# A change to a kernel

A Trainium2 kernel in raw Bass. Each change is traced through the code before it is run; then its result is given, and at the end why.

## The inputs

From the reference program:

~~~python
D_MODEL = 1024
BATCH = 1
SEQ = 256
DEPTH = 1
MEM_LEN = 256
MEM_HEADS = 4
MEM_HEAD_DIM = D_MODEL // MEM_HEADS
A_HEADS = 8
A_HEAD_DIM = 64
A_WIDTH = A_HEADS * A_HEAD_DIM
MOBA_BLOCK = 256
MOBA_TOPK = 3
B_HEADS = 4
B_QK_DIM = 64
B_V_DIM = 2 * B_QK_DIM
B_QK_WIDTH = B_HEADS * 2 * B_QK_DIM
B_WIDTH = B_HEADS * B_V_DIM
MIX_WIDTH = A_WIDTH + B_WIDTH
IN_WIDTH = 3 * A_WIDTH + 2 * B_QK_WIDTH + B_WIDTH
IN_SPLITS = [A_WIDTH, 2 * A_WIDTH, 3 * A_WIDTH, 3 * A_WIDTH + B_QK_WIDTH, 3 * A_WIDTH + 2 * B_QK_WIDTH]
N_ATT_HEADS = A_HEADS + B_HEADS
REL_BUCKETS = 32
REL_MAX_DIST = 128
D_FF = -(-8 * D_MODEL // (3 * 256)) * 256
Q_BLOCK = 128
EPS = 1e-6
NEG_INF = -1e30
DEPTH_2 = 2
HEAD_DIM = 64
ATTN_Q_HEADS = 8
ATTN_KV_HEADS = 2
ATTN_GROUP = ATTN_Q_HEADS // ATTN_KV_HEADS
WINDOW = 128
ATTN_BLOCK = 128
ROPE_THETA = 10000.0
ATTN_WIDTH = ATTN_Q_HEADS * HEAD_DIM
KV_WIDTH = ATTN_KV_HEADS * HEAD_DIM
CONV_WIDTH = D_MODEL // 2
SHORT_CONV_K = 3
GLA_HEADS = 4
def setup_inputs(seed=0):
    out = dict(first_inputs(seed))
    for name, value in second_inputs(seed + 1).items():
        if name != "x":
            out[name + "_2"] = value
    return out
def setup_inputs(seed=0):
    import zlib
    import numpy as np
    out = dict(_drawn_inputs(seed))
    spreads = {}
    factors = {'moba_out_g': 3.037,
     'diff_subln_g': 3.437,
     'cross_norm_g': 8.0,
     'mem_norm_g': 8.0,
     'ffn_norm_g': 3.022,
     'ffn_conv_b_2': 3.083,
     'ple_norm_2': 5.677,
     'hy_q_norm_2': 8.0,
     'hy_k_norm_2': 8.0,
     'gla_gate_bias_2': 2.961,
     'gla_o_norm_2': 3.019,
     'hy_sinks_2': 6.493}
    for name, (base, spread) in spreads.items():
        noise = np.random.default_rng([zlib.crc32(name.encode()), seed]).standard_normal(out[name].shape)
        drawn = base * np.exp(spread * noise) if base else spread * noise
        out[name] = __import__('jax').numpy.asarray(drawn.astype(out[name].dtype))
    for name, factor in factors.items():
        out[name] = (out[name] * factor).astype(out[name].dtype)
    return out
~~~

## The kernel

This version passes the check below. Parts that the changes do not touch are left out, as marked.

~~~python
from contextlib import ExitStack
import math
import numpy as np
import concourse.bass as bass
from concourse import mybir
F32 = mybir.dt.float32
F32R = mybir.dt.float32r
I32 = mybir.dt.int32
U8 = mybir.dt.uint8
ALU = mybir.AluOpType
ACT = mybir.ActivationFunctionType
AX_X = mybir.AxisListType.X
P = 128
# ... lines 14 to 19 left out
U = 3
# ... lines 21 to 31 left out
LEVELS = (64, 32, 16, 8, 4, 2, 1)
# ... lines 33 to 47 left out
PHASES = [("w_in", 12, 0), ("w_ck", 4, 0), ("w_out", 4, 0), ("w_cq", 4, 0), ("w_cv", 4, 0), ("w_co", 4, 0),
          ("up0", FT, 0), ("down0", FT // 2, 1), ("hy_in", 9, 0), ("hy_out", 4, 0), ("up1", FT, 0),
          ("down1", FT // 2, 1), ("proj1", 1, 1), ("gate1", 4, 0), ("gla_in", 12, 0), ("gla_out", 4, 0),
# ... lines 51 to 60 left out
class Counts:
    def __init__(self, engine):
        self.engine, self.taken, self.sent = engine, {}, {}
        self.per_turn = {}
    def next(self, sem, events=1):
        self.taken[sem] = self.taken.get(sem, 0) + events
        return self.taken[sem]
    def one(self, sem):
        self.sent[sem] = self.sent.get(sem, 0) + 1
        return 1
    def each(self, n, body, peel=3, ahead_of_loop=None):
# ... lines 72 to 80 left out
        if turns:
            start = [(d, s, v, v - before.get((id(d), s), 0)) for d, s, v in counts() if s not in self.per_turn]
# ... lines 83 to 99 left out
def program(nc, io, out):
    with ExitStack() as stack:
# ... lines 102 to 126 left out
        level_mask = sb("level_mask", [len(LEVELS) + 1, P], U8)
# ... lines 128 to 147 left out
        H = place["at"]
        H_SIZE = 52 * 1024
        TR = H + H_SIZE
        assert TR + 20 * 1024 <= nc.sbuf_usable_end, (TR + 20 * 1024, nc.sbuf_usable_end)
        KB = 1024
# ... lines 153 to 207 left out
        gla = at("gla", H, [24, T])
# ... lines 209 to 211 left out
        level_mask_f = at("level_mask_f", H + 38 * KB, [(len(LEVELS) + 1) * P])
        gla_e = at("gla_e", H + 42 * KB, [4, T])
        gla_w = [at("gla_w0", H + 46 * KB, [4, T]), at("gla_w1", TR + 8 * KB, [4, T])]
        gla_lr = at("gla_lr", H + 50 * KB, [T])
        gla_o = at("gla_o", TR, [8, T])
        gla_z = at("gla_z", TR + 12 * KB, [4, T])
# ... lines 218 to 245 left out
        lr_hi_done, lr_split, o_squared = sem("lr_hi_done"), sem("lr_split"), sem("o_squared")
        lr_ready, logit_done, soft_done, decay_done, expo_done, level_ready, gla_scores_done, silu_done = (
            sem(s) for s in ("lr_ready", "logit_done", "soft_done", "decay_done", "expo_done", "level_ready",
                             "gla_scores_done", "silu_done"))
        got_x = [sem(f"got_x{i}") for i in range(KT // 2)]
        got_const, got_par, got_conv, got_mem, got_bias, got_small, got_rope, got_p, got_gla = (sem(s) for s in (
            "got_const", "got_par", "got_conv", "got_mem", "got_bias", "got_small", "got_rope", "got_p", "got_gla"))
        bias_stored, masked_row, out_stored = sem("bias_stored"), sem("masked_row"), sem("out_stored")
        cleared = sem("cleared")
        act_own, dve_own, pool_own = sem("act_own"), sem("dve_own"), sem("pool_own")
        def pcol(name, i=0):
            if not isinstance(name, str):
                return name[:, i:i + 1]
            c = PCOL[name] + i
            return par[:, c:c + 1]
        def reused(n):
            return not isinstance(n, int) or n >= U
        def over(ap, n):
            return ap.unsqueeze(1).broadcast_to([P, n, ap.shape[-1]])
        def along(ap, n):
            return ap.unsqueeze(2).broadcast_to([P, ap.shape[-1], n])
        def flat(ap):
            return ap.rearrange("p a t -> p (a t)")
        def tile_at(ap, j):
            return flat(ap)[:, bass.ds(j * T, T)]
        def as_tiles(ap, width=T):
            return ap.rearrange("p (f t) -> p f t", t=width)
        def pair_at(ap, j):
            return as_tiles(flat(ap)[:, bass.ds(j * 2 * T, 2 * T)])
        def right_halves(ap, n):
            return ap.rearrange("p (b x t) -> p b x t", x=2, t=n)[:, :, 1, :]
        def maps_of(b, t):
            return range(b % 2 + 4 * (b // 2), 4 * (b // 2) + (4 if t else 8), 2)
        restart = flat(gla_w[0])
        def head_squares(b):
            return sq[:, b, :] if b < 2 else flat(gla_w[1])[:, (b - 2) * 2 * T:(b - 1) * 2 * T]
        block = stack.enter_context(nc.Block())
        @block.sync
        def _(sp):
            count = Counts(sp)
            def load(c, slot):
                if reused(c):
                    sp.wait_ge(lo_dve, c - (U - 1))
                    sp.wait_ge(lo_pool, c - (U - 1))
                sp.dma_start(raw[:, slot, :], io["weights"][bass.ds(c, 1)].rearrange("o p c -> p (o c)")).then_inc(loaded[slot], 16)
            def stream(first, last):
                count.each(last - first, lambda i, im: load(i + first, (im + first) % U))
            sp.dma_start(par[:, 0:N_PARAM], io["par"][:, 0:N_PARAM]).then_inc(got_par, 16)
            for i in range(KT // 2):
                sp.dma_start(x[:, 2 * i:2 * i + 2, :], io["x_t"][:, 2 * i:2 * i + 2, :]).then_inc(got_x[i], 16)
                if i < 2:
                    half = slice(i * CHUNK // 2, (i + 1) * CHUNK // 2)
                    sp.dma_start(raw[:, 0, half], io["weights"][0][:, half]).then_inc((first_half_loaded, loaded[0])[i], 16)
            sp.dma_start(const[:], io["const"]).then_inc(got_const, 16)
            load(1, 1)
            load(2, 2)
            sp.dma_start(onehot[0:N_BUCKETS + 1, :], io["onehot"]).then_inc(got_small, 16)
            sp.dma_start(table[0:N_BUCKETS, :], io["rel_bias_table"]).then_inc(got_small, 16)
            lambdas = io["diff_lambda"].rearrange("l a b -> (l a b)").partition_broadcast(P)
            sp.dma_start(lam_in[:].rearrange("p a b -> p (a b)"), lambdas).then_inc(got_small, 16)
            sp.dma_start(sinks[:], io["hy_sinks_2"].rearrange("l h -> (l h)").partition_broadcast(P)).then_inc(got_small, 16)
# ... lines 307 to 318 left out
            stream(7, FIRST["up0"] + U)
            sp.dma_start(par[:, CONV_COL:N_PCOLS], io["par"][:, CONV_COL:N_PCOLS]).then_inc(got_conv, 16)
            sp.dma_start(rope_i[:], io["positions_2"].rearrange("b s -> (b s)").partition_broadcast(P)).then_inc(got_rope, 16)
            stream(FIRST["up0"] + U, FIRST["down1"])
            sp.dma_start(p_in[:], io["p_t"][0]).then_inc(got_p, 16)
            stream(FIRST["down1"], FIRST["gla_in"])
# ... lines 325 to 327 left out
            stream(FIRST["gla_in"], FIRST["down2"])
            sp.dma_start(p_in[:], io["p_t"][1]).then_inc(got_p, 16)
            stream(FIRST["down2"], CHUNKS)
            for i in range(KT // 2):
                sp.wait_ge(x_gated, KT // 2 + i + 1)
                sp.dma_start(out[:, 2 * i:2 * i + 2, :], x[:, 2 * i:2 * i + 2, :]).then_inc(out_stored, 16)
            sp.wait_ge(out_stored, 16 * (KT // 2))
        @block.tensor
        def _(pe):
            count = Counts(pe)
            due = {}
            free_at = {}
            def acquire(b):
                if b in free_at:
                    pe.wait_ge(*free_at[b])
            def fill(b, last, full, drained):
                if last is not None:
                    last.then_inc(full, 1)
                due[drained] = due.get(drained, 0) + 1
                free_at[b] = (drained, due[drained])
                return free_at[b]
            def mm(out, lhsT, rhs, start=True, stop=True):
                return pe.matmul(out, lhsT, rhs, start=start, stop=stop, skip_group_check=True)
            def turn(out, src, n=P):
                return pe.transpose(out, src, ident[0:n, 0:n])
            def chunk(name, j, jm, moving, fresh=False):
                c, n = j + FIRST[name], j + FIRST_OUT[name]
                slot, bank = (FIRST[name] + jm) % U, G[(FIRST_OUT[name] + jm) % U]
                halves = isinstance(c, int) and c == 0
                if halves:
                    pe.wait_ge(first_half_lo, 1)
                else:
                    pe.wait_ge(lo_dve, c + 1)
                    pe.wait_ge(lo_pool, c + 1)
                if reused(n):
                    pe.wait_ge(evicted, n - (U - 1))
                for k in range(KT):
                    if halves and k == KT // 2:
                        pe.wait_ge(lo_dve, 1)
                        pe.wait_ge(lo_pool, 1)
                    if fresh:
                        pe.wait_ge(x_split, count.next(x_split))
                    for f in range(2):
                        cols = slice(k * 2 * P + f * P, k * 2 * P + (f + 1) * P)
                        to = bank[:, f * T:(f + 1) * T]
                        mm(to, w_hi[:, slot, cols], moving[0][:, k, :], k == 0 and f == 0, False)
                        mm(to, w_hi[:, slot, cols], moving[1][:, k, :], False, False)
                        last = mm(to, w_lo[:, slot, cols], moving[0][:, k, :], False, k == KT - 1)
                last.then_inc(chunk_done, 1)
            def chunk_tokens(name, j, jm, x_parts):
                c, n = j + FIRST[name], j + FIRST_OUT[name]
                slot, bank = (FIRST[name] + jm) % U, G[(FIRST_OUT[name] + jm) % U]
                pe.wait_ge(lo_dve, c + 1)
                pe.wait_ge(lo_pool, c + 1)
                pe.wait_ge(evicted, n - (U - 1))
                for k in range(KT):
                    for t in range(TT):
                        to, cols = bank[:, t * 2 * P:(t + 1) * 2 * P], slice(k * 2 * P, (k + 1) * 2 * P)
                        x_hi, x_lo = (part[:, k, t * P:(t + 1) * P] for part in x_parts)
                        mm(to, x_hi, w_hi[:, slot, cols], k == 0 and t == 0, False)
                        mm(to, x_hi, w_lo[:, slot, cols], False, False)
                        last = mm(to, x_lo, w_hi[:, slot, cols], False, k == KT - 1)
                last.then_inc(chunk_done, 1)
            def turn_scale(scale, evictions):
                pe.wait_ge(evicted, evictions)
# ... lines 393 to 396 left out
            def chunk_k(name, j, jm, moving, k0):
                c, slot = j + FIRST[name], (FIRST[name] + jm) % U
                first = isinstance(j, int) and j == 0
                final = isinstance(j, int) and j == COUNT[name] - 1
# ... lines 401 to 422 left out
            def outputs(name, moving):
                def body(j, jm):
                    fresh = isinstance(j, int) and j == 0
# ... lines 426 to 446 left out
            def score_tiles(q, key, q0, t):
                keys = (t + 1) * P
                for b in range(4 if t else 2):
                    acquire(b)
                    for i, m in enumerate(maps_of(b, t)):
                        half = slice((m % 2) * 64, (m % 2) * 64 + 64)
                        last = mm(D[b][:, i * keys:(i + 1) * keys], q[half, q0 + m // 2, t * P:(t + 1) * P], key(m)[half, 0:keys])
# ... lines 454 to 548 left out
            def ffn(layer, moving):
                outputs(f"up{layer}", moving)
# ... lines 551 to 603 left out
            embedding(1, B)
            def gla_chunk(j):
                if 4 <= j < 8:
                    chunk_tokens("gla_in", j, j % U, A)
                else:
                    chunk("gla_in", j, j % U, A, fresh=j == 0)
            gla_chunk(0)
            norm_sum()
            pe.wait_ge(lr_split, count.next(lr_split))
            acquire(0)
            for k in range(KT):
                mm(D[0][0:16, 0:T], gla_wlr_hi[:, k, :], A[0][:, k, :], k == 0, False)
                mm(D[0][0:16, 0:T], gla_wlr_hi[:, k, :], A[1][:, k, :], False, False)
                last = mm(D[0][0:16, 0:T], gla_wlr_lo[:, k, :], A[0][:, k, :], False, k == KT - 1)
            fill(0, last, full_dve, lr_ready)
            gla_chunk(1)
            pe.wait_ge(lr_ready, count.next(lr_ready))
            for b in (1, 2):
                acquire(b)
                for f in range(2):
                    h = 2 * (b - 1) + f
                    last = mm(D[b][:, f * T:(f + 1) * T], gla_up[0:16, h * P:(h + 1) * P], gla_lr[0:16, :])
                fill(b, last, full_dve, drained_dve)
            gla_chunk(2)
            turn_scale(rstd, FIRST_OUT["gla_in"] + 1)
            gla_chunk(3)
            def gla_level(i):
                if i == 0:
                    pe.wait_ge(evicted, FIRST_OUT["gla_in"] + 4)
                else:
                    pe.wait_ge(level_ready, count.next(level_ready))
                for t in range(TT):
                    b = (2 * i + t) % 4
                    cols = slice(t * P, (t + 1) * P)
                    acquire(b)
                    for h in range(4):
                        if i == 0:
                            last = mm(D[b][:, h * P:(h + 1) * P], gla[:, 4 + h, cols], gla[:, h, cols])
                        else:
                            k = gla_w[i % 2][:, h, cols]
                            last = mm(D[b][:, h * P // 2:(h + 1) * P // 2], k, right_halves(k, LEVELS[i - 1]))
                    fill(b, last, full_dve, drained_dve)
            gla_chunk(4)
            gla_level(0)
            gla_chunk(5)
            for i in range(1, len(LEVELS) + 1):
                gla_level(i)
                if i % 2:
                    gla_chunk(6 + i // 2)
            pe.wait_ge(level_ready, count.next(level_ready))
            acquire(0)
            for h in range(4):
                last = mm(D[0][:, h * P:(h + 1) * P], gla_w[0][:, h, 0:P], gla_w[0][:, h, P:2 * P])
            fill(0, last, full_dve, gla_scores_done)
            pe.wait_ge(evicted, FIRST_OUT["gla_in"] + 8)
            pe.wait_ge(gla_scores_done, count.next(gla_scores_done))
            for b in range(4):
                acquire(b)
                for f in range(2):
                    v = slice((2 * b + f) * P, (2 * b + f + 1) * P)
                    to = D[b][:, f * T:(f + 1) * T]
                    mm(to[:, 0:P], gla_v[:, 0, v], gla_s[:, 0, b, :], f == 0, True)
                    mm(to[:, P:T], gla_v[:, 0, v], gla_s[:, 2, b, :], False, False)
                    last = mm(to[:, P:T], gla_v[:, 1, v], gla_s[:, 1, b, :], False, True)
                fill(b, last, full_act, drained_act)
            for pair in range(2):
                acquire(pair)
                for i in range(2):
                    pe.wait_ge(o_squared, count.next(o_squared))
                    for f in range(2):
                        last = mm(D[pair][:, i * T:(i + 1) * T], ones, head_squares(2 * pair + i)[:, f * T:(f + 1) * T],
                                  f == 0 and i == 0, f == 1)
                fill(pair, last, full_dve, mean_done)
            gla_chunk(10)
            gla_chunk(11)
            for j in range(COUNT["gla_out"]):
                chunk("gla_out", j, j % U, B, fresh=j == 0)
            ffn(2, A)
            embedding(2, B)
        @block.scalar
        def _(act):
# ... lines 685 to 688 left out
            def split_hi(c, slot):
                if isinstance(c, int) and c >= CHUNKS:
                    return
                act.wait_ge(loaded[slot], count.next(loaded[slot], 16))
                if reused(c):
                    act.wait_ge(chunk_done, c - (U - 1))
                fn(w_hi[:, slot, :], raw[:, slot, :]).then_inc(hi_done, 1)
            def ahead(name, j, jm):
                split_hi(j + (FIRST[name] + AHEAD), (FIRST[name] + jm + AHEAD) % U)
# ... lines 698 to 708 left out
            def squares(i, src, sums=sq_sum, ring=sq, gain=None):
# ... lines 710 to 712 left out
                if gain is None:
                    last = fn(to, flat(src[:, 2 * i:2 * i + 2, :]), ACT.Square)
# ... lines 715 to 735 left out
            def weigh_values(heads, per_bank, probs_t, att, after):
                for step in range(heads + 1):
                    if step < heads:
                        from_bank(probs_t[:, step % 4, 0:3 * P], D[step % 2][:, 0:3 * P])
                    if step >= 1 and (step - 1) % per_bank == per_bank - 1:
                        i = (step - 1) // per_bank
                        from_bank(flat(att[:, 2 * i:2 * i + 2, :]), D[2 + i][:])
                        act.wait_ge(drained_act, count.sent[drained_act])
                        after(i)
            def square_of(att):
                def after(i):
                    fn(sq[:, i, :], flat(att[:, 2 * i:2 * i + 2, :]), ACT.Square).then_inc(sq_for_pe, 1)
# ... lines 748 to 826 left out
            def gated_body(j, jm):
                ahead("up0", j, jm)
                if isinstance(j, int) and j == 0:
# ... lines 830 to 832 left out
                if not isinstance(j, int) or j >= 1:
# ... lines 834 to 850 left out
            for i in range(3):
                act.wait_ge(evicted, out_count("hy_in", i))
                tiles = slice(2 * i, min(2 * i + 2, 5))
                fn(flat(hy_rot[:, tiles, :]), flat(hy[:, tiles, :]), ACT.Square).then_inc(sq_for_pe, 1)
# ... lines 855 to 857 left out
            from_bank(flat(hy_v), D[1][:, 0:T])
# ... lines 859 to 875 left out
            def conv_ffn(layer, moving, ple_moving):
                name = f"up{layer}"
# ... lines 878 to 882 left out
                def body(j, jm):
                    early = isinstance(j, int)
# ... lines 885 to 903 left out
                fn(flat(p_hi), flat(p_in)).then_inc(p_hi_done, 1)
# ... lines 905 to 907 left out
                for j in range(COUNT[f"gate{layer}"]):
# ... lines 909 to 912 left out
                    fn(flat(ple_sig[:, j % 2, :, :]), flat(ple_z[:, j % 2, :, :]), ACT.Sigmoid).then_inc(act_done, 1)
# ... lines 914 to 920 left out
            def gla_ahead(j):
                ahead("gla_in", j, j % U)
            def decays(i):
                act.wait_ge(decay_done, count.next(decay_done))
                e = flat((gla_e, gla_z)[i % 2])
                fn(e, e, ACT.Exp, scale=1.0 / 16.0).then_inc(expo_done, 1)
            act.wait_ge(got_gla, count.next(got_gla, 16 * 3))
            fn(flat(gla_wlr_hi), flat(gla_wlr)).then_inc(lr_hi_done, 1)
# ... lines 929 to 933 left out
            fn(flat(gla_e), flat(gla_e), ACT.Exp).then_inc(act_own, count.one(act_own))
            act.wait_ge(act_own, count.sent[act_own])
            fn(flat(gla_e), flat(gla_e), ACT.Ln, bias=ones[:, 0:1]).then_inc(soft_done, 1)
            decays(1)
            gla_ahead(3)
            def open_gate(i):
                act.wait_ge(evicted, out_count("gla_in", i))
                og = flat(gla[:, 2 * i:2 * i + 2, :])
                return fn(og, og, ACT.Silu)
            for i in range(1, len(LEVELS) + 1):
                decays(i + 1)
                for j in {1: (4,), 2: (5, 6), 3: (7,), 5: (8,), 7: (9,)}.get(i, ()):
# ... lines 946 to 948 left out
            for b in range(4):
                from_bank(flat(gla_o[:, 2 * b:2 * b + 2, :]), D[b][:])
                act.wait_ge(drained_act, count.sent[drained_act])
                fn(head_squares(b), flat(gla_o[:, 2 * b:2 * b + 2, :]), ACT.Square).then_inc(o_squared, 1)
# ... lines 953 to 966 left out
        def _(dve):
            count = Counts(dve)
            def mul(out, a, b):
                return dve.tensor_tensor(out, a, b, ALU.mult)
# ... lines 971 to 976 left out
            def split_lo(c, slot, first=0):
                if isinstance(c, int) and c >= CHUNKS:
# ... lines 979 to 982 left out
            def ahead(name, j, jm):
                split_lo(j + (FIRST[name] + AHEAD), (FIRST[name] + jm + AHEAD) % U)
# ... lines 985 to 987 left out
            def lo_parts(moving, first, src, gains=None):
                for f in range(len(src)):
# ... lines 990 to 993 left out
                    else:
                        fused(lo, src[f], gains[f], hi, ALU.mult, ALU.subtract).then_inc(x_split, 1)
# ... lines 996 to 1000 left out
            def mean(bank, features, width=T, m=mean_sq):
                dve.wait_ge(full_dve, count.next(full_dve))
                dve.tensor_scalar(m[:, 0:width], D[bank][:, 0:width], 1.0 / features, EPS, ALU.mult, ALU.add).then_inc(mean_done, count.one(mean_done))
            def refine(to, width=T, m=mean_sq, r=rough):
# ... lines 1005 to 1007 left out
                fused(n, m, -0.5, r, ALU.mult, ALU.mult).then_inc(dve_own, count.one(dve_own))
                dve.wait_ge(dve_own, count.sent[dve_own])
                mul(n, n, r).then_inc(dve_own, count.one(dve_own))
                dve.wait_ge(dve_own, count.sent[dve_own])
                fused(to[:, 0:width], n, 1.5, r, ALU.add, ALU.mult).then_inc(dve_own, count.one(dve_own))
# ... lines 1013 to 1016 left out
            def evict(name, j, jm, to, scale=rstd, split=True):
                mul(to, bank_of(name, j, jm), over(scale[:], 2)).then_inc(evicted, count.one(evicted))
                if split:
                    ahead(name, j, jm)
            def negate_max(s, t, cols, maps=8):
                dve.tensor_reduce(row_max[:, t, 0:maps], s[:, :, cols], AX_X, ALU.max).then_inc(dve_own, count.one(dve_own))
                dve.wait_ge(dve_own, count.sent[dve_own])
                dve.tensor_scalar(neg_max[:, t, 0:maps], row_max[:, t, 0:maps], -1.0, None, ALU.mult).then_inc(max_done, 1)
            def normalise(s, t, cols, width):
                return mul(s[:, :, cols], s[:, :, cols], along(row_rec[:, t, :], width))
# ... lines 1027 to 1045 left out
            def evict_tokens(name, j, to, scale, split=True):
                mul(to, bank_of(name, j, j % U), along(scale[:], 2 * P)).then_inc(evicted, count.one(evicted))
# ... lines 1048 to 1060 left out
            for j in range(W_IN_Q):
                first_chunk(j)
                if j == 1:
                    dve.wait_ge(got_small, count.next(got_small, 16 * 4))
                    mul(lam_mul[:], lam_in[:, 0::2, :], lam_in[:, 1::2, :]).then_inc(dve_own, count.one(dve_own))
                    dve.wait_ge(dve_own, count.sent[dve_own])
                    dve.tensor_reduce(lam_dot[:], lam_mul[:], AX_X, ALU.add).then_inc(lam_dots_done, 1)
                    dve.tensor_scalar(subln_g[:], pcol("diff_subln_g"), 1.0 - LAMBDA_INIT, None, ALU.mult).then_inc(dve_own, count.one(dve_own))
# ... lines 1069 to 1079 left out
            def score_tiles(s, bias):
                for t, cols in ((1, TILE1), (0, TILE0)):
                    for b in range(4 if t else 2):
                        maps = maps_of(b, t)
                        dve.wait_ge(full_dve, count.next(full_dve))
                        fused(s[:, maps.start:maps.stop:2, cols], as_tiles(D[b][:], (t + 1) * P), QK_SCALE,
                                        bias(maps, slice(0 if t else P, 2 * P)), ALU.mult, ALU.add).then_inc(drained_dve, count.one(drained_dve))
# ... lines 1087 to 1111 left out
            for t, cols, width in ((1, TILE1, 2 * P), (0, TILE0, P)):
                reciprocals(t)
                second = row_rec[:, t, 1::2]
                dve.tensor_scalar(second, second, neg_lam[:, 0:1], None, ALU.mult).then_inc(dve_own, count.one(dve_own))
# ... lines 1116 to 1123 left out
            mul(att_a[:], att_a[:], over(mean_sq[:, 0:T], 4)).then_inc(mixed_ready, count.one(mixed_ready))
# ... lines 1125 to 1129 left out
            for b, (m, r) in enumerate(((mean_sq, rough), (sq[:, 0, :], sq[:, 1, :]))):
                refine(m, 2 * T, m, r)
                tiles = att_b[:, 2 * b:2 * b + 2, :]
                mul(tiles, tiles, as_tiles(m[:, 0:2 * T])).then_inc(mixed_ready, count.one(mixed_ready))
# ... lines 1134 to 1142 left out
            for b in range(4):
                dve.wait_ge(full_dve, count.next(full_dve))
                dve.tensor_scalar(scores_mem[:, 2 * b:2 * b + 2, :], as_tiles(D[b][:]), 0.0625, None, ALU.mult).then_inc(drained_dve, count.one(drained_dve))
# ... lines 1146 to 1162 left out
            def down(layer, between=None, first=0):
                name = f"down{layer}"
                def body(j, jm):
                    ahead(name, j + first, jm + first)
                    if between and isinstance(j, int) and j < 2:
# ... lines 1168 to 1177 left out
            def rope_angles(i):
# ... lines 1179 to 1186 left out
                if i == 0:
                    c = [slice(PCOL[name], PCOL[name] + KT) for name in ("final_norm_g", "mix_norm_2")]
                    step(mul(both_g[:], par[:, c[0]], par[:, c[1]]))
                    dve.wait_ge(got_rope, 16)
                    step(dve.tensor_copy(rope_a[:], rope_i[:]))
                    step(mul(rope_a[:], rope_a[:], inv_freq.broadcast_to([P, T])))
                step(dve.tensor_scalar(rope_n[:], rope_a[:], shift, 1.0 / two_pi, ALU.add, ALU.mult))
                step(dve.tensor_scalar(rope_n[:], rope_n[:], magic, None, ALU.add))
                step(dve.tensor_scalar(rope_n[:], rope_n[:], magic, None, ALU.subtract))
                step(fused(r, rope_n[:], -c1, rope_a[:], ALU.mult, ALU.add))
                step(fused(r, rope_n[:], -c2, r, ALU.mult, ALU.add))
                step(fused(r, rope_n[:], -c3, r, ALU.mult, ALU.add))
# ... lines 1199 to 1204 left out
            def gated_hid(j, jm):
                dve.wait_ge(act_done, count.next(act_done))
                dve.wait_ge(evicted, j + (FIRST_OUT["up0"] + 1))
                mul(hid[:, jm % U, :], gate_act[:, jm % U, :], up_z[:, jm % U, :]).then_inc(hid_done, count.one(hid_done))
            def gated_body(j, jm):
                early = isinstance(j, int)
# ... lines 1211 to 1213 left out
                mul(gate_z[:, jm, :], z[:, 0, :], rstd[:]).then_inc(gate_done, 1)
                mul(up_z[:, jm, :], z[:, 1, :], rstd[:]).then_inc(evicted, count.one(evicted))
# ... lines 1216 to 1233 left out
            fused(mean_sq[:, 0:T], D[STAT][:, 0:T], 1.0 / DM, rstd[:], ALU.mult, ALU.mult).then_inc(dve_own, count.one(dve_own))
            dve.wait_ge(dve_own, count.sent[dve_own])
            mul(mean_sq[:, 0:T], mean_sq[:, 0:T], rstd[:]).then_inc(dve_own, count.one(dve_own))
# ... lines 1237 to 1239 left out
            mul(rstd_mem[:], rstd_mem[:], rstd[:]).then_inc(dve_own, count.one(dve_own))
            dve.wait_ge(dve_own, count.sent[dve_own])
            tiles_of = (slice(0, 2), slice(2, 4), slice(4, 5))
            for i in range(3):
                hy_evict(i, split=i == 2)
                dve.wait_ge(evicted, count.sent[evicted])
                for f in range(tiles_of[i].start, tiles_of[i].stop):
                    gain = pcol("hy_k_norm_2" if f == 4 else "hy_q_norm_2")
                    last = dve.tensor_scalar(hy_qk[:, f, :], hy[:, f, :], gain, None, ALU.mult)
# ... lines 1249 to 1258 left out
            mul(hy_cos[:], hy_qk[:], over(cos_t[:], 5)).then_inc(dve_own, count.one(dve_own))
            for i in range(3):
# ... lines 1261 to 1263 left out
                mul(hy_rot[:, tiles, :], as_tiles(D[(3, STAT, 0)[i]][:, 0:n * T]), over(sin_t[:], n)).then_inc(drained_dve, count.one(drained_dve))
# ... lines 1265 to 1268 left out
            for i in (2, 0, 1):
# ... lines 1270 to 1272 left out
                mul(tiles, tiles, as_tiles(m[:, 0:width])).then_inc(qk_rotated, count.one(qk_rotated))
            hy_evict(5)
            hy_evict(6)
            for t, cols in score_tiles(hy_scores, lambda maps, c: over(window[:, c], len(maps))):
# ... lines 1277 to 1280 left out
                dve.tensor_scalar(neg_max[:, t, :], row_max[:, t, :], -1.0, None, ALU.mult).then_inc(dve_own, count.one(dve_own))
# ... lines 1282 to 1297 left out
            mul(hy_conv_in[:, :, 2:2 + T], hy[:, 10:14, :], hy[:, 14:18, :]).then_inc(dve_own, count.one(dve_own))
            dve.wait_ge(dve_own, count.sent[dve_own])
            for tap in range(3):
                for f in range(4):
                    w = pcol("hy_conv_w_2", tap * 4 + f)
                    src = hy_conv_in[:, f, tap:tap + T]
                    if tap == 0:
                        dve.tensor_scalar(hy_conv[:, f, :], src, w, None, ALU.mult).then_inc(dve_own, count.one(dve_own))
                    else:
                        fused(hy_conv[:, f, :], src, w, hy_conv[:, f, :], ALU.mult, ALU.add).then_inc(dve_own, count.one(dve_own))
# ... lines 1308 to 1310 left out
            for i in range(2):
                tiles = hy_conv[:, 2 * i:2 * i + 2, :]
                mul(tiles, tiles, hy[:, 6 + 2 * i:8 + 2 * i, :]).then_inc(mixed_ready, count.one(mixed_ready))
# ... lines 1314 to 1316 left out
            for f in range(KT):
                fused(x[:, f, :], x[:, f, :], pcol("final_norm_g", f), rstd[:], ALU.mult, ALU.mult).then_inc(dve_own, count.one(dve_own))
            dve.wait_ge(dve_own, count.sent[dve_own])
            residual("hy_out", A, "ffn_norm_2")
            def conv_ffn(layer, ple_moving):
                name = f"up{layer}"
                def tap_column(tap, f, j):
                    return par[:, bass.ds(j + (CONV_COL + ((layer - 1) * 3 + tap) * 2 * FT + f * FT), 1)]
                def taps(j, jm):
# ... lines 1326 to 1328 left out
                    for f in range(2):
                        o = conv_out[:, m, f, :]
                        fused(o, conv_in[:, m, f, 1:1 + T], tap_column(1, f, j), o, ALU.mult, ALU.add).then_inc(dve_own, count.one(dve_own))
                    dve.wait_ge(dve_own, count.sent[dve_own])
                    for f in range(2):
                        o = conv_out[:, m, f, :]
                        last = fused(o, conv_in[:, m, f, 0:T], tap_column(0, f, j), o, ALU.mult, ALU.add)
# ... lines 1336 to 1339 left out
                def conv_hidden(j, jm):
                    dve.wait_ge(act_done, count.next(act_done))
                    dve.wait_ge(dve_own, count.sent[dve_own])
                    mul(conv_hid[:, jm % U, :], conv_gelu[:, jm % U, :], conv_out[:, jm % U, 1, :]).then_inc(hid_done, count.one(hid_done))
                def body(j, jm):
                    early = isinstance(j, int)
                    if early and j == 0:
                        token_norm()
                    mul(conv_in[:, jm, :, 2:2 + T], bank_of(name, j, jm), over(rstd[:], 2)).then_inc(evicted, count.one(evicted))
# ... lines 1349 to 1367 left out
                sub(flat(p_lo), flat(p_in), flat(p_hi).bitcast(F32)).then_inc(p_split, 1)
# ... lines 1369 to 1372 left out
                def finish(j):
                    dve.wait_ge(act_done, count.next(act_done))
                    m, pair = ple_mul[:, j % 2, :, :], x[:, 2 * j:2 * j + 2, :]
                    mul(m, ple_sig[:, j % 2, :, :], as_tiles(D[j][:])).then_inc(drained_dve, count.one(drained_dve))
                    dve.wait_ge(drained_dve, count.sent[drained_dve])
                    add(pair, pair, m).then_inc(x_gated, count.one(x_gated))
                for j in range(COUNT[gate]):
                    if j == 0:
                        ahead(gate, 0, 0)
                        token_norm()
                    evict(gate, j, j % U, ple_z[:, j % 2, :, :], split=False)
                    finish(j)
                    if 0 < j < 3:
                        ahead(gate, j, j % U)
                    if layer == 1:
                        dve.wait_ge(x_gated, count.sent[x_gated])
                        prep_pair(A, "mix_norm_2", KT, x, j)
                ahead(gate, 3, 0)
            conv_ffn(1, B)
            def gla_evict(j, split=True):
                if j == 0:
                    token_norm()
                if j < 2:
                    fused(gla[:, 2 * j:2 * j + 2, :], bank_of("gla_in", j, j % U), float(P) ** -0.5, over(rstd[:], 2),
                                    ALU.mult, ALU.mult).then_inc(evicted, count.one(evicted))
                    ahead("gla_in", j, j % U)
                elif 4 <= j < 8:
                    evict_tokens("gla_in", j, gla_v[:, :, (j - 4) * 2 * P:(j - 3) * 2 * P], rstd_tok)
                else:
                    evict("gla_in", j, j % U, gla[:, 2 * j:2 * j + 2, :], split=split)
            sums = flat(gla_g)
            def blocks(ap, level):
                return flat(ap).rearrange("p (b h t) -> p b h t", h=2, t=level)
            def exponents(i):
                e = (gla_e, gla_z)[i % 2]
                if i <= len(LEVELS):
                    level = LEVELS[i - 1]
                    s, to = blocks(gla_g, level), blocks(e, level)
                    n = 4 * T // (2 * level)
                    middle = s[:, :, 0, level - 1:level].broadcast_to([P, n, level])
                    if level == 64:
                        dve.tensor_copy(to[:, :, 1, :], s[:, :, 1, :]).then_inc(dve_own, count.one(dve_own))
                    else:
                        sub(to[:, :, 1, :], s[:, :, 1, :], middle).then_inc(dve_own, count.one(dve_own))
                    sub(to[:, :, 0, :], middle, s[:, :, 0, :]).then_inc(decay_done, 1)
                    return
                s4 = gla_g[:].rearrange("p h (c t) -> p h c t", t=64)
                e4 = e[:].rearrange("p h (c t) -> p h c t", t=64)
                for c in range(2):
                    sub(e4[:, :, c, :], s4[:, :, c, 63:64].broadcast_to([P, 4, 64]), s4[:, :, c, :]).then_inc(dve_own, count.one(dve_own))
                dve.wait_ge(dve_own, count.sent[dve_own])
                add(e4[:, :, 0, :], e4[:, :, 0, :], s4[:, :, 1, 63:64].broadcast_to([P, 4, 64])).then_inc(dve_own, count.one(dve_own))
                dve.tensor_copy(e4[:, :, 2, :], s4[:, :, 2, :]).then_inc(dve_own, count.one(dve_own))
                add(e4[:, :, 3, :], s4[:, :, 3, :], s4[:, :, 2, 63:64].broadcast_to([P, 4, 64])).then_inc(decay_done, 1)
            def decayed(i):
                e = (gla_e, gla_z)[i % 2]
                dve.wait_ge(expo_done, count.next(expo_done))
                level = LEVELS[i - 1] if i <= len(LEVELS) else P
                to, ev = blocks(gla_w[i % 2], level), blocks(e, level)
                q, k = (flat(gla[:, f:f + 4, :]).rearrange("p (b h t) -> p b h t", h=2, t=level) for f in (0, 4))
                mul(to[:, :, 0, :], k[:, :, 0, :], ev[:, :, 0, :]).then_inc(dve_own, count.one(dve_own))
                mul(to[:, :, 1, :], q[:, :, 1, :], ev[:, :, 1, :]).then_inc(level_ready, count.one(level_ready))
            def keep_level(i):
                dve.wait_ge(drained_dve, count.sent[drained_dve])
                for t in range(TT):
                    dve.wait_ge(full_dve, count.next(full_dve))
                    to, keep, found = gla_s[:, t, :, :], over(level_mask[:, i, :], 4), as_tiles(D[(2 * i + t) % 4][:], P)
                    if i > 0:
                        n = LEVELS[i - 1]
                        to = to.rearrange("p h (b x t) -> p h b x t", x=2, t=n)[:, :, :, 1, :]
                        keep = right_halves(level_mask[:, i, :], n).unsqueeze(1).broadcast_to([P, 4, P // (2 * n), n])
                        found = D[(2 * i + t) % 4][:, 0:2 * P].rearrange("p (h b t) -> p h b t", h=4, t=n)
                    dve.copy_predicated(to, keep, found).then_inc(drained_dve, count.one(drained_dve))
            dve.wait_ge(lr_hi_done, count.next(lr_hi_done))
            sub(flat(gla_wlr_lo), flat(gla_wlr), flat(gla_wlr_hi).bitcast(F32)).then_inc(lr_split, 1)
            gla_evict(0)
            dve.wait_ge(full_dve, count.next(full_dve))
            mul(gla_lr[0:16, :], D[0][0:16, 0:T], rstd[0:16, :]).then_inc(lr_ready, 1)
            gla_evict(1)
            dve.tensor_copy(flat(level_mask), level_mask_f[:]).then_inc(dve_own, count.one(dve_own))
            for b in range(2):
                dve.wait_ge(full_dve, count.next(full_dve))
                for f in range(2):
                    h = 2 * b + f
                    last = dve.tensor_scalar(gla_z[:, h, :], D[1 + b][:, f * T:(f + 1) * T], pcol("gla_gate_bias_2", h), None, ALU.add)
                    if f == 0:
                        last.then_inc(dve_own, count.one(dve_own))
                last.then_inc(drained_dve, count.one(drained_dve))
            dve.wait_ge(dve_own, count.sent[dve_own])
            dve.wait_ge(drained_dve, count.sent[drained_dve])
            fused(flat(gla_e), flat(gla_z), -1.0, flat(gla_z), ALU.mult, ALU.min).then_inc(logit_done, 1)
            gla_evict(2)
            dve.wait_ge(soft_done, count.next(soft_done))
            fused(flat(gla_z), flat(gla_z), 0.0, flat(gla_e), ALU.min, ALU.subtract).then_inc(dve_own, count.one(dve_own))
            dve.wait_ge(dve_own, count.sent[dve_own])
            dve.wait_ge(cleared, 1)
            dve.tensor_tensor_scan(sums, restart, flat(gla_z), 0.0, ALU.mult, ALU.add).then_inc(dve_own, count.one(dve_own))
            dve.wait_ge(dve_own, count.sent[dve_own])
            exponents(1)
            turned_scale(rstd_tok)
            gla_evict(3, split=False)
            dve.wait_ge(evicted, count.sent[evicted])
            evictions = {1: 4, 2: 5, 3: 6, 5: 7, 7: 8}
            for i in range(1, len(LEVELS) + 1):
                if i > 1:
                    dve.wait_ge(level_ready, count.sent[level_ready])
                exponents(i + 1)
                decayed(i)
                if i == 1:
                    ahead("gla_in", 3, 0)
                keep_level(i - 1)
                if i in evictions:
                    gla_evict(evictions[i])
            decayed(len(LEVELS) + 1)
            keep_level(len(LEVELS))
            gla_evict(9, split=False)
            dve.wait_ge(full_dve, count.next(full_dve))
            dve.tensor_copy(gla_s[:, 2, :, :], as_tiles(D[0][:], P)).then_inc(gla_scores_done, 1)
            ahead("gla_in", 9, 9 % U)
            def gate_head(h):
                if h != 1:
                    dve.wait_ge(silu_done, count.next(silu_done))
                dve.wait_ge(o_squared, count.next(o_squared))
                gate = gla[:, 16 + 2 * h:18 + 2 * h, :]
                mul(gate, gate, gla_o[:, 2 * h:2 * h + 2, :]).then_inc(dve_own, count.one(dve_own))
                dve.wait_ge(dve_own, count.sent[dve_own])
            def scale_head(h):
                scale = (mean_sq[:], sq[:, 0, :])[h // 2][:, (h % 2) * T:(h % 2 + 1) * T]
                mul(gla_o[:, 2 * h:2 * h + 2, :], gla[:, 16 + 2 * h:18 + 2 * h, :], over(scale, 2)).then_inc(mixed_ready, count.one(mixed_ready))
            def split_head(h):
                lo_parts(B, 2 * h, [gla_o[:, 2 * h + f, :] for f in range(2)], [pcol("gla_o_norm_2", f) for f in range(2)])
            gate_head(0)
            gate_head(1)
            mean(0, 2 * P, 2 * T)
            mean(1, 2 * P, 2 * T, sq[:, 0, :])
            refine(mean_sq, 2 * T)
# ... lines 1509 to 1515 left out
            ahead("gla_in", 10, 10 % U)
# ... lines 1517 to 1525 left out
            ahead("gla_in", 11, 11 % U)
# ... lines 1527 to 1529 left out
        def _(pool):
            count = Counts(pool)
            def split_lo(c, slot):
                if isinstance(c, int) and c >= CHUNKS:
# ... lines 1534 to 1537 left out
            def ahead(name, j, jm):
                split_lo(j + (FIRST[name] + AHEAD), (FIRST[name] + jm + AHEAD) % U)
# ... lines 1540 to 1557 left out
            def stream(name):
                count.each(COUNT[name], lambda j, jm: ahead(name, j, jm))
# ... lines 1560 to 1567 left out
                    all_squares()
            for j in range(W_IN_Q, COUNT["w_in"]):
                ahead("w_in", j, j % U)
            stream("w_ck")
            residual("w_out")
            stream("w_cq")
            stream("w_cv")
            residual("w_co")
            stream("up0")
            stream("down0")
            all_squares()
            all_squares(gain_sq_sum, gain_sq)
            stream("hy_in")
            residual("hy_out")
            for layer in (1, 2):
                stream(f"up{layer}")
                stream(f"down{layer}")
                all_squares()
                stream(f"proj{layer}")
                for j in range(COUNT[f"gate{layer}"]):
                    if layer == 1 and j >= 1:
                        add_squares(j - 1)
                    if layer == 1 and j == 3:
                        add_squares(3)
                    ahead(f"gate{layer}", j, j % U)
                if layer == 1:
                    pool.memset(gla_s[:], 0.0)
                    pool.memset(restart, 1.0).then_inc(pool_own, 1)
                    pool.wait_ge(pool_own, 1)
                    pool.memset(restart[:, 0::64], 0.0).then_inc(cleared, 1)
                    stream("gla_in")
                    residual("gla_out")
def constants():
    c = np.zeros((P, N_CONST), np.float32)
    i = np.arange(P)
    c[i, C_IDENT + i] = 1.0
    c[:, C_ONES:C_ONES + P] = 1.0
    c[:, C_HALF:C_HALF + P] = (i[:, None] // 64 == i[None, :] // 64)
    low = i[i % 64 < 32]
    c[low + 32, C_ROT + low] = -1.0
    c[low, C_ROT + low + 32] = 1.0
    c[(i + 64) % P, C_SWAP + i] = 1.0
    dist = P + i[:, None] - np.arange(2 * P)[None, :]
    c[:, C_WIN:C_WIN + 2 * P] = np.where((dist >= 0) & (dist < P), 0.0, MASKED)
    exponent = -np.arange(0, 64, 2, dtype=np.float32) / np.float32(64)
    c[:, C_FREQ] = np.power(np.float32(10000.0), exponent)[i % 32]
    dist = N_DIST - P - 1 - np.arange(N_DIST)
    exact = N_BUCKETS // 2
    ratio = np.log(np.maximum(dist, exact).astype(np.float32) / np.float32(exact)) / np.float32(math.log(P / exact))
    large = np.minimum(exact + (ratio * np.float32(N_BUCKETS - exact)).astype(np.int32), N_BUCKETS - 1)
    bucket = np.where(dist < 0, N_BUCKETS, np.where(dist < exact, dist, large))
    onehot = np.zeros((N_BUCKETS + 1, N_DIST), np.float32)
    onehot[bucket, np.arange(N_DIST)] = 1.0
    s, t = i[:, None], i[None, :]
    masks = [s == t] + [(s // (2 * n) == t // (2 * n)) & (s % (2 * n) < n) & (t % (2 * n) >= n) for n in LEVELS]
    return {"const": c, "onehot": onehot, "level_mask": np.concatenate(masks, axis=1).astype(np.float32)}
def layout(inputs):
    a = {name: np.asarray(v) for name, v in inputs.items()}
    def features_first(v):
        return v.T.reshape(-1, P, v.shape[0]).transpose(1, 0, 2)
    def over_outputs(w):
        return w.reshape(KT, P, -1, 2 * P).transpose(2, 1, 0, 3).reshape(-1, P, CHUNK)
    def gate_and_up(gate, up):
        both = np.stack([gate.reshape(KT, P, FT, P), up.reshape(KT, P, FT, P)], axis=3)
# ... lines 1632 to 1634 left out
    up2, gla_w = a["ffn_w_up_2"], a["gla_w_in_2"][0]
    low_rank = 2 * DM
    weights = {
# ... lines 1638 to 1641 left out
        "gla_in": over_outputs(np.concatenate([gla_w[:, :low_rank], gla_w[:, low_rank + 16:]], axis=1)),
        "gla_out": over_outputs(a["gla_w_out_2"][0])}
    for i in range(2):
        weights[f"up{i + 1}"] = gate_and_up(up2[i][:, :FF], up2[i][:, FF:])
# ... lines 1646 to 1651 left out
    moved = {
# ... lines 1653 to 1655 left out
        "gla_w_lr": gla_w[:, low_rank:low_rank + 16].reshape(KT, P, 16).transpose(1, 0, 2)}
# ... lines 1657 to 1670 left out
~~~

## The check

Each version is built for the chip and then run in the instruction-level simulator with its race detector on. The run must end, and the outputs must be finite and agree with the reference within bounds. A version can fail by a data race, a semaphore race, a deadlock, NaN or inf, wrong values, a read of memory that it has not written, or a refusal by the build. The simulator fills memory that was never written with NaN and refuses most reads of bytes that still belong to an earlier tile.

## Change 1, to the kernel above

~~~diff
--- before.py
+++ after.py
@@ -274,6 +274,8 @@
             return as_tiles(flat(ap)[:, bass.ds(j * 2 * T, 2 * T)])
         def right_halves(ap, n):
             return ap.rearrange("p (b x t) -> p b x t", x=2, t=n)[:, :, 1, :]
+        def blocks(ap, level):
+            return flat(ap).rearrange("p (b h t) -> p b h t", h=2, t=level)
         def maps_of(b, t):
             return range(b % 2 + 4 * (b // 2), 4 * (b // 2) + (4 if t else 8), 2)
         restart = flat(gla_w[0])
@@ -631,7 +633,7 @@
                 if i == 0:
                     pe.wait_ge(evicted, FIRST_OUT["gla_in"] + 4)
                 else:
-                    pe.wait_ge(level_ready, count.next(level_ready))
+                    pe.wait_ge(level_ready, count.next(level_ready, 2))
                 for t in range(TT):
                     b = (2 * i + t) % 4
                     cols = slice(t * P, (t + 1) * P)
@@ -650,7 +652,7 @@
                 gla_level(i)
                 if i % 2:
                     gla_chunk(6 + i // 2)
-            pe.wait_ge(level_ready, count.next(level_ready))
+            pe.wait_ge(level_ready, count.next(level_ready, 2))
             acquire(0)
             for h in range(4):
                 last = mm(D[0][:, h * P:(h + 1) * P], gla_w[0][:, h, 0:P], gla_w[0][:, h, P:2 * P])
@@ -1401,8 +1403,6 @@
                 else:
                     evict("gla_in", j, j % U, gla[:, 2 * j:2 * j + 2, :], split=split)
             sums = flat(gla_g)
-            def blocks(ap, level):
-                return flat(ap).rearrange("p (b h t) -> p b h t", h=2, t=level)
             def exponents(i):
                 e = (gla_e, gla_z)[i % 2]
                 if i <= len(LEVELS):
@@ -1428,10 +1428,7 @@
                 e = (gla_e, gla_z)[i % 2]
                 dve.wait_ge(expo_done, count.next(expo_done))
                 level = LEVELS[i - 1] if i <= len(LEVELS) else P
-                to, ev = blocks(gla_w[i % 2], level), blocks(e, level)
-                q, k = (flat(gla[:, f:f + 4, :]).rearrange("p (b h t) -> p b h t", h=2, t=level) for f in (0, 4))
-                mul(to[:, :, 0, :], k[:, :, 0, :], ev[:, :, 0, :]).then_inc(dve_own, count.one(dve_own))
-                mul(to[:, :, 1, :], q[:, :, 1, :], ev[:, :, 1, :]).then_inc(level_ready, count.one(level_ready))
+                mul(*(blocks(a, level)[:, :, 1, :] for a in (gla_w[i % 2], gla[:, 0:4, :], e))).then_inc(level_ready, 1)
             def keep_level(i):
                 dve.wait_ge(drained_dve, count.sent[drained_dve])
                 for t in range(TT):
@@ -1475,7 +1472,7 @@
             evictions = {1: 4, 2: 5, 3: 6, 5: 7, 7: 8}
             for i in range(1, len(LEVELS) + 1):
                 if i > 1:
-                    dve.wait_ge(level_ready, count.sent[level_ready])
+                    dve.wait_ge(level_ready, count.next(level_ready, 2))
                 exponents(i + 1)
                 decayed(i)
                 if i == 1:
@@ -1595,7 +1592,20 @@
                     pool.memset(restart, 1.0).then_inc(pool_own, 1)
                     pool.wait_ge(pool_own, 1)
                     pool.memset(restart[:, 0::64], 0.0).then_inc(cleared, 1)
-                    stream("gla_in")
+                    for j in range(4):
+                        ahead("gla_in", j, j % U)
+                    pool.wait_ge(decay_done, count.next(decay_done))
+                    for i in range(1, len(LEVELS) + 2):
+                        if i <= len(LEVELS):
+                            pool.wait_ge(decay_done, count.next(decay_done))
+                        pool.wait_ge(expo_done, count.next(expo_done))
+                        level = LEVELS[i - 1] if i <= len(LEVELS) else P
+                        key = [blocks(a, level)[:, :, 0, :] for a in (gla_w[i % 2], gla[:, 4:8, :], (gla_e, gla_z)[i % 2])]
+                        pool.tensor_tensor(*key, ALU.mult).then_inc(level_ready, 1)
+                        for j in {1: (4,), 2: (5, 6), 3: (7,), 5: (8,), 7: (9,)}.get(i, ()):
+                            ahead("gla_in", j, j % U)
+                    for j in (10, 11):
+                        ahead("gla_in", j, j % U)
                     residual("gla_out")
 def constants():
     c = np.zeros((P, N_CONST), np.float32)
~~~

### Trace

1. The hunks in order.
 - `blocks` moves from the vector block up to program scope.
 - The tensor queue's waits on `level_ready`, in `gla_level` and before the `gla_scores_done` matmuls, step by 2 instead of 1.
 - `decayed(i)` on vector loses the key multiply (the `[:, :, 0, :]` half). It keeps the query half, which writes `gla_w[i % 2]` and increments `level_ready` by 1.
 - The vector loop's wait changes from `count.sent[level_ready]` to `count.next(level_ready, 2)`.
 - On the Pool queue `stream("gla_in")` becomes a hand-written sequence. It does splits 0..3, then eight key multiplies that wait on `decay_done` and `expo_done`, with splits 4..9 between them, then splits 10 and 11.

2. Names and operands. `blocks` uses `flat`, defined above it, and `gla`, `gla_w`, `gla_e` and `gla_z` are in program scope. `mul(*(...))` unpacks to out, query, e, as the old multiply did. `pool.tensor_tensor(*key, ALU.mult)` takes out, k and e, three fp32 SBUF views of `[P, b, level]` with 512 elements per partition. GpSimd may read and write SBUF, and none of these is in PSUM. `gla[:, 4:8, :]` is the old `f = 4` view. The operands are legal.

3. Is k written before Pool reads it? k comes from evictions 2 and 3. Before the loop vector runs `dve.wait_ge(evicted, count.sent[evicted])`, then `exponents(2)` raises `decay_done` to 2. Pool first waits for 1, then at i=1 for 2. Pool level 1 therefore follows both evictions.

4. Are the e buffers safe? At i=1, `gla_z` is exponentiated by scalar, and `expo_done` 1 precedes the Pool read. `exponents(3)` overwrites `gla_z` at vector i=2 after `level_ready >= 2`. In the middle, `exponents(5)` at i=4 follows `level_ready >= 6`, so both level-3 readers are done. `exponents(8)` at i=7 overwrites `gla_e` after `level_ready >= 12`, so both level-6 readers are done. The doubled wait covers the second reader, provided each total means what it says.

5. Can Pool overwrite `gla_w` while the tensor queue still reads it? Pool level 3 writes `gla_w[1]`, read by `gla_level(1)`. Its wait is `decay_done >= 4`, given by `exponents(4)` at vector i=3. That comes after `keep_level(1)` of i=2, which waits on `full_dve` for both token tiles. Level 7 is alike: `exponents(8)` follows `keep_level(5)`. Level 2 overwrites `restart`, whose scan finished before `exponents(1)`.

6. Pool level 8 skips the `decay_done` wait, because of `if i <= len(LEVELS)`. It writes `gla_w[0]`, read by `gla_level(6)`. `expo_done` 8 descends from `exponents(8)`, which precedes `keep_level(6)`, so that wait alone does not order it. Between Pool levels 7 and 8 stands `ahead("gla_in", 9, ...)`. `AHEAD` and the Pool split's waits are left out. Scalar's split waits `chunk_done >= c - 2`. If `AHEAD` is 3 and Pool waits for that split, it waits for chunk 9, issued after `gla_level(7)`, and the access is ordered. This place cannot be settled from the printed lines.

7. Does any wait cycle arise? Pool level 1 follows split 3, whose chunk precedes `gla_level(0)`. If `AHEAD` is 3, split 6 follows chunk 6, issued after `gla_level(1)`, whose Pool half is already issued. Splits 7, 8 and 9 sit behind Pool levels 3, 5 and 7, and chunks 7, 8 and 9 follow the same levels on the tensor queue. No cycle appears.

8. Now the semaphore with two incrementing queues. The tensor queue waits for 2 at level 1, 4 at level 2, up to 14 at level 7, then 16. Can a total of 2i be met by the wrong pair? For level 1, vector's second increment comes after its own wait for 2, and Pool's second needs `decay_done` 3, from `exponents(3)` behind the same wait. At level 4, vector's fifth increment is behind its wait for 8, and Pool's fifth needs `decay_done` 6, behind that wait too. Levels 1 to 6 close this way.

9. Level 7 is different. The loop's last wait, at i=7, is for 12. Vector then issues `exponents(8)`, `decayed(7)` (its seventh increment), `keep_level(6)`, `gla_evict(8)`, and after the loop `decayed(len(LEVELS) + 1)`, its eighth. No `level_ready >= 14` wait lies between the seventh and the eighth.

10. Does some other line put Pool's seventh increment before vector's eighth?
 - `decayed(8)` waits for `expo_done` 8: scalar's `decays(8)`, behind `exponents(8)`, with no Pool level 7 in it.
 - `keep_level(6)` waits for the level-6 matmuls, needing only Pool level 6.
 - `gla_evict(8)` needs chunk 8, issued before `gla_level(6)`.
 - Its split may depend on SP's load, whose `lo_pool >= c - (U - 1)` looks back to an earlier Pool split, before Pool level 7 if `AHEAD` is 3.

 None of the printed waits contains Pool's level-7 multiply.

11. Thus eight vector increments plus six Pool increments make 14. `pe.wait_ge(level_ready, count.next(level_ready, 2))` in `gla_level(7)` can then pass with Pool's key half of `gla_w[1]` unwritten. The Trainium skill states that engines run independently and synchronise only through semaphores, so Pool may lag. In the old code one queue made every increment, and 7 could only mean level 7.

12. Likely timing: vector does copies, an eviction and a split before its eighth multiply, so Pool's seventh probably lands first and the values would be right. The ambiguity remains, and a detector that follows ordering can see it. The final wait for 16 needs all sixteen increments and is sound.

13. The firmest finding is the level-7 wait for 14, which vector's unguarded eighth increment can meet in place of Pool's seventh. A data race on `gla_w[1]` is its consequence, and step 6 stays open. Wrong values would need an unlikely lag. The forecast is a semaphore race; the remaining chance of a pass lies in a detector that sees only the order that occurs.

Verdict before the run: it fails with a semaphore race (chance of passing: 24 in 100).

### Result

The version failed with a semaphore race.

~~~text
SemaphoreRace: DVE (I-10203) increments semaphore 153:level_ready from 14 to 15 and is not ordered after PE (I-5825)'s wait for it >= 14, which can be met by Pool (I-11068) (incremented it to 14) and also by this update: on hardware the wait may pass after either.
~~~

## Trying a fix

Steps 9 to 11 found this fault: DVE I-10203 is `decayed(len(LEVELS) + 1)`, PE I-5825 waits for 14 in `gla_level(7)`, and Pool I-11068 is a counted increment. Vector needs a wait for 14; Pool's eighth, open in step 6, should follow vector's eighth.

~~~diff
--- before.py
+++ after.py
@@ -1481,4 +1481,5 @@
                 if i in evictions:
                     gla_evict(evictions[i])
+            dve.wait_ge(level_ready, count.next(level_ready, 2))
             decayed(len(LEVELS) + 1)
             keep_level(len(LEVELS))
@@ -1599,4 +1600,6 @@
                         if i <= len(LEVELS):
                             pool.wait_ge(decay_done, count.next(decay_done))
+                        else:
+                            pool.wait_ge(level_ready, 2 * len(LEVELS) + 1)
                         pool.wait_ge(expo_done, count.next(expo_done))
                         level = LEVELS[i - 1] if i <= len(LEVELS) else P
~~~

Vector's next count is 14, so its eighth increment follows both level-7 halves. Pool's wait for 15 puts its eighth after vector's eighth, and hence after `keep_level(6)`, which also orders the overwrite of `gla_w[0]`. Neither wait needs an increment behind itself, so no cycle appears. The left-out split waits and a hidden race elsewhere remain the risk; a pass is likely. Chance of passing: 86 in 100.

The patched version passed the check.

The pass confirms that the two waits together remove the race; neither ran alone, and the patched version was not run on a chip. It cures the fault: vector's wait for 14 closes the case in the message. Pool's wait for 15 gives up the overlap of the level-8 halves, and may be more order than needed if split 9 already waits for chunk 9. A semaphore of Pool's own, with the tensor queue waiting on both, would also close the case in the message; this was not run, and it would leave step 6's question open.

## Why change 1 failed

The rule for a `>=` wait: an increment that the wait did not count is safe when it is ordered after the wait, or after the increments that the wait counted; it races when it is ordered after neither and can make up the total in place of a counted one. Vector's eighth was ordered after neither. The patch orders it after the counted increments, through vector's own wait for 14. Before the change, one queue made every increment, so 7 meant level 7.

A chip could be harmed (not run). The Trainium skill's overview says engines run in parallel and synchronise only through semaphores, so a late Pool would let the matmuls read `gla_w[1]` before its key half is written.

The trace in hindsight. The forecast was right, and steps 9 to 11 decided it. Step 12's guess that Pool's seventh lands first agrees with the message.

Step 1 is loose in "eight key multiplies that wait on `decay_done` and `expo_done`": the eighth has no `decay_done` wait of its own, as step 6 sets out; it only stands behind level 7's wait for 8 on the same queue.

Steps 6, 7 and 10 lean on left-out lines, with `AHEAD` taken as 3. The result leaves step 6's doubt open for the failing version. In the patched version it does not arise: Pool's eighth multiply waits for 15, which needs vector's eighth increment, and that one follows `keep_level(6)` on the vector queue.

To carry over. When a change splits work so that two engines increment one counting semaphore, check at each wait, the last trips above all, whether one engine can run an extra increment ahead and make up the total in place of the other's missing one.
